# A change to a kernel

A Trainium2 kernel in raw Bass. Each change is traced through the code before it is run; then its result is given, and at the end why.

## The inputs

From the reference program:

~~~python
D_MODEL = 1024
BATCH = 1
SEQ = 256
DEPTH = 1
ROPE_THETA = 10000.0
NORM_EPS = 1e-6
Q_BLOCK = 128
MLA_HEADS = 8
MLA_NOPE_DIM = 64
MLA_ROPE_DIM = 32
MLA_QK_DIM = MLA_NOPE_DIM + MLA_ROPE_DIM
MLA_V_DIM = 64
MLA_Q_LORA = 768
MLA_KV_LORA = 256
MLA_WIDTH = MLA_HEADS * MLA_V_DIM
DIFF_HEADS = 4
DIFF_HEAD_DIM = 64
DIFF_V_DIM = 2 * DIFF_HEAD_DIM
DIFF_WIDTH = DIFF_HEADS * DIFF_V_DIM
N_BRANCHES = 2
IN_WIDTH = MLA_Q_LORA + MLA_KV_LORA + MLA_ROPE_DIM + 3 * DIFF_WIDTH + N_BRANCHES * D_MODEL
N_EXPERTS = 32
TOP_K = 4
D_EXPERT = D_MODEL
SWIGLU_ALPHA = 1.702
SWIGLU_LIMIT = 7.0
kernel_name = 'hybrid_mla_diffattn_gated_moe'
~~~

The reference program's inputs, by name, type and shape:

~~~text
x: float32 [1, 256, 1024]
attn_norm: float32 [1, 1024]
w_in: float32 [1, 1024, 4640]
mla_q_lat_norm: float32 [1, 768]
mla_kv_lat_norm: float32 [1, 256]
mla_w_uq: float32 [1, 768, 768]
mla_w_ukv: float32 [1, 256, 1024]
mla_q_norm: float32 [1, 96]
mla_k_norm: float32 [1, 96]
diff_q_norm: float32 [1, 64]
diff_k_norm: float32 [1, 64]
diff_lambda_q1: float32 [1, 64]
diff_lambda_k1: float32 [1, 64]
diff_lambda_q2: float32 [1, 64]
diff_lambda_k2: float32 [1, 64]
diff_subln: float32 [1, 128]
w_branch_mla: float32 [1, 512, 1024]
w_branch_diff: float32 [1, 512, 1024]
w_out: float32 [1, 1024, 1024]
ffn_norm: float32 [1, 1024]
w_router: float32 [1, 1024, 32]
b_router: float32 [1, 32]
w_mlp1: float32 [1, 32, 1024, 2048]
b_mlp1: float32 [1, 32, 2048]
w_mlp2: float32 [1, 32, 1024, 1024]
b_mlp2: float32 [1, 32, 1024]
~~~

## The kernel

This version passes the check below. Parts that the changes do not touch are left out, as marked.

~~~python
import math
from contextlib import ExitStack
import numpy as np
import concourse.bass as bass
from concourse import mybir
F32 = mybir.dt.float32
F32R = mybir.dt.float32r
I32 = mybir.dt.int32
ALU = mybir.AluOpType
ACT = mybir.ActivationFunctionType
AX = mybir.AxisListType
P = 128
SEQ, D = 256, 1024
NM = SEQ // P
KD = D // P
EPS = 1e-6
HA, NOPE, ROPE_A, VA = 8, 64, 32, 64
QK_A = NOPE + ROPE_A
Q_LORA, KV_LORA = 768, 256
KQ, KKV = Q_LORA // P, KV_LORA // P
HD, DD = 4, 64
SUB, DV = 2 * HD, 2 * DD
WA, WD = HA * VA, HD * DV
LAMBDA_INIT = 0.8 - 0.6 * math.exp(-0.3 * 0)
E, TOP_K, F = 32, 4, D
ALPHA, LIMIT = 1.702, 7.0
SLOTS = 64
ROUNDS = SEQ // SLOTS
PAIRS = E // 2
JOBS = ROUNDS * PAIRS
COLS = ROUNDS * E + 2
O_Q, O_KV = 0, Q_LORA
O_DQ = Q_LORA + KV_LORA + ROPE_A
O_DK, O_DV, O_GATE = O_DQ + WD, O_DQ + 2 * WD, O_DQ + 3 * WD
KVW = KV_LORA + ROPE_A
HALF = 512
RING, SLOT = 12, 2048
HEAD_RING = 8
BUFFERS = RING - 1 - HEAD_RING
HEAD_HOMES, HI_HOMES = (0, 1, 2, 3, 6, 7, 8, 9), (4, 5, 10)
DOUBLE, QUAD = 2 * SLOT, 4 * SLOT
EXTRA = 2
WIDE = RING // 2 + EXTRA
QUADS = WIDE // 2
ONCE = (46, 47, 59)
WIDE_FROM = 22
FRONT_PAIRS = 5
UP_HALVED = (6, 7)
QUARTER = HALF // 2
UNITS = ((0, 0), (1, 0), (0, 1), (1, 1), (2, 0), (2, 1), (3, 0), (3, 1))
Y_BANKS, SCATTER_BANKS = (4, 5, 6, 7), ((0, 1), (2, 3), (0, 1), (4, 5))
STORES = 6
WARM = 11
FIRST_PARTS, FIRST_BANKS = (range(2), range(2, 6), range(6, KD)), (6, 7, 5)
JOB_CHUNKS = 3 * KD // 2
CYCLE = 2 * JOB_CHUNKS
FRONT, LAST = FRONT_PAIRS * JOB_CHUNKS, (PAIRS - FRONT_PAIRS) // 2
assert CYCLE % WIDE == 0 and ONCE[2] == FRONT - 1 and FRONT_PAIRS + 2 * LAST + 1 == PAIRS
BIG = 1e30
QKA_ORDER = (0, 4, 1, 5, 2, 6, 3, 7)
SENTINEL = 3e38
FAR = 1024.0
def head_chunks():
    out = []
    for c0, n in ((O_Q, Q_LORA // 2), (O_Q + Q_LORA // 2, Q_LORA // 2), (O_KV, KVW), (O_DQ, WD), (O_DK, WD)):
        out += [("w_in", k, KD // 2, c0, n) for k in (0, KD // 2)]
    out += [("w_uq", k, 2, 0, HA * QK_A) for k in range(0, KQ, 2)]
    out += [("w_ukv", 0, KKV, 0, HA * (NOPE + VA))]
    out += [("w_in", k, KD // 2, O_DV, WD) for k in (0, KD // 2)]
    for g in range(2 * D // HALF):
        out += [("w_in", k, KD // 2, O_GATE + g * HALF, HALF) for k in (0, KD // 2)]
    out += [("w_bd", 0, WD // P, h * HALF, HALF) for h in range(2)]
    out += [("w_ba", 0, WA // P, h * HALF, HALF) for h in range(2)]
    out += [("w_out", k, KD // 2, h * HALF, HALF) for h in range(2) for k in (0, KD // 2)]
    return out
HEAD = head_chunks()
NHEAD = len(HEAD)
FREE_AT = NHEAD - 6, NHEAD - 4, NHEAD - 3, NHEAD - 2, NHEAD, NHEAD
HALF_FREE = {3: NHEAD - 5, 4: NHEAD - 4, 5: NHEAD - 3, 6: NHEAD - 1}
SPLIT = [n for n, c in enumerate(HEAD) if c[0] not in ("w_uq", "w_ukv")]
def ring_place(n):
    return n - NHEAD - sum(c < n - NHEAD for c in ONCE)
def slot_of(n):
    if n - NHEAD in ONCE:
        return WIDE + ONCE.index(n - NHEAD)
    return ring_place(n) % WIDE
HALVED = [n for n in range(NHEAD, NHEAD + FRONT)
          if n - NHEAD not in ONCE and (slot_of(n) in HALF_FREE and ring_place(n) < WIDE or WIDE <= ring_place(n) < WIDE + 4)]
def in_quad(n):
    return WIDE_FROM <= n - NHEAD and n - NHEAD not in ONCE and (n ^ 1) - NHEAD not in ONCE
def transfers(s, end):
    return sum(2 if n in HALVED else 0 if in_quad(n) and n % 2 else 1 for n in range(NHEAD, end) if slot_of(n) == s)
def lap_of(n):
    return transfers(slot_of(n), n + 1)
QUAD_0 = (slot_of(NHEAD + FRONT - 2) // 2 + 1) % QUADS
assert NHEAD % 2 == 0 and all(slot_of(n) % 2 == n % 2 for n in range(NHEAD, NHEAD + FRONT - 1) if n - NHEAD not in ONCE)
def first_laps(s):
    return transfers(s, NHEAD + FRONT)
def quad_slot(at):
    return 2 * ((QUAD_0 + at) % QUADS)
def quad_lap(at):
    return first_laps(quad_slot(at)) + (QUAD_0 + at) // QUADS + (1 if (QUAD_0 + at) % QUADS >= QUAD_0 else 0)
def end_slot(c):
    return quad_slot(c // 2) + c % 2
SPLIT_AT = (JOB_CHUNKS + KD) // 2
def split_lap():
    return first_laps(quad_slot(SPLIT_AT) + 1) + 1
def end_lap(c):
    if c % 2 == 0:
        return quad_lap(c // 2) + JOB_CHUNKS // QUADS * LAST
    splits = LAST if end_slot(c) == quad_slot(SPLIT_AT) + 1 else 0
    return first_laps(end_slot(c)) + splits + sum(end_slot(i) == end_slot(c) for i in range(c + 1))
UP = [n for n, c in enumerate(HEAD) if c[0] in ("w_uq", "w_ukv")]
HEAD_AT = [P * sum(nk * cols for _, _, nk, _, cols in HEAD[:n]) for n in range(NHEAD)]
def chunk_index(matrix, k, c0):
    return next(n for n, (w, k0, nk, c, _) in enumerate(HEAD) if (w, c) == (matrix, c0) and k0 <= k < k0 + nk)
def build(nc, x, x_turned, g_turned, q_lat_norm, kv_lat_norm, b1, b2, head_w, expert_q, last_q, rows, out):
    ctx = ExitStack()
    with ctx:
        def sb(name, cols, dt=F32, parts=P):
            return ctx.enter_context(nc.sbuf_tensor(name, [parts, cols], dt))
        sems = {}
        def sem(name):
            if name not in sems:
                sems[name] = ctx.enter_context(nc.semaphore(name))
            return sems[name]
        with nc.sbuf_tensor("ring_s", [P, RING * SLOT], F32R) as ring_s, \
             nc.sbuf_tensor("feat_s", [P, KD * SEQ], F32R) as feat_s, \
# ... lines 129 to 133 left out
        feat_r = sb("feat_r", KD * SEQ)
# ... lines 135 to 141 left out
        qkT_r = sb("qkT_r", 2 * HA * SEQ)
# ... lines 143 to 146 left out
        partial = late_r[:, DOUBLE + 3 * HALF - SEQ:]
# ... lines 148 to 151 left out
        acc = v3(acc_r[:], NM)
# ... lines 153 to 183 left out
        ident, before, ones = sb("ident", P), sb("before", P), sb("ones", P)
# ... lines 185 to 203 left out
        weightT = sb("weightT", SEQ, parts=2 * E)
        fullest = sb("fullest", 2)
        fullest_i = sb("fullest_i", 1, I32)
# ... lines 207 to 214 left out
        def head_slot(n, cols=SLOT):
            s = HEAD_HOMES[n % HEAD_RING]
            return ring[:, s * SLOT:s * SLOT + cols]
# ... lines 218 to 222 left out
        def split_views(n):
            _, _, nk, _, cols = HEAD[n]
            lo = HEAD_HOMES[n % HEAD_RING] * SLOT
            lo = ring_s[:, lo:lo + nk * cols]
            if n == NHEAD - 2:
                return tok_s[:, 0:nk * cols], lo
            hi = HI_HOMES[(n if n < NHEAD - 2 else n - 2) % BUFFERS] * SLOT
            return ring_s[:, hi:hi + nk * cols], lo
# ... lines 231 to 246 left out
        def _(sp):
            for n, (_, _, nk, _, cols) in enumerate(HEAD):
                src = head_w[HEAD_AT[n]:HEAD_AT[n] + P * nk * cols].rearrange("(p n) -> p n", p=P)
                if n < 2:
                    for q in range(2):
                        c = slice(q * 2 * SEQ, (q + 1) * 2 * SEQ)
                        if n == 0:
                            sp.dma_start(tok_r[:, c], x_turned[:, c]).then_inc(sem(f"xT_landed{q}"), 16)
                        c = slice(q * 2 * cols, (q + 1) * 2 * cols)
                        sp.dma_start(head_slot(n, nk * cols)[:, c], src[:, c])\
                          .then_inc(head_landed[n] if q else sem(f"first_landed{n}"), 16)
                    if n == 0:
                        sp.dma_start(tok_r[:, 4 * SEQ:], x_turned[:, 4 * SEQ:]).then_inc(sem("xT_landed2"), 16)
                    continue
                if 4 <= n < 4 + NM:
                    sp.dma_start(acc[:, n - 4], x[(n - 4) * P:(n - 3) * P, :]).then_inc(sem(f"x_landed{n - 4}"), 16)
# ... lines 263 to 269 left out
                sp.dma_start(head_slot(n, nk * cols), src).then_inc(head_landed[n % HEAD_RING], 16)
            def load_half(n, a):
                pair, c = (n - NHEAD) // JOB_CHUNKS, (n - NHEAD) % JOB_CHUNKS
                part = slice(c % 2 * DOUBLE + a * SLOT, c % 2 * DOUBLE + (a + 1) * SLOT)
                sp.dma_start(slot(n)[:, a * SLOT:(a + 1) * SLOT], expert_q[pair, c // 2, :, part])\
                  .then_inc(landed[slot_of(n)], 16)
            firsts = [n for n in range(NHEAD, NHEAD + FRONT) if n - NHEAD not in ONCE]
            for n in firsts:
                place, s_ = ring_place(n), slot_of(n)
                if in_quad(n):
                    if n % 2 == 0:
                        pair, c = (n - NHEAD) // JOB_CHUNKS, (n - NHEAD) % JOB_CHUNKS
                        last = next(i for i in range(NHEAD, n) if i - NHEAD not in ONCE and ring_place(i) == place + 1 - WIDE)
                        sp.wait_ge(ring_used, last + 1)
                        home = pool_r[:, 0:QUAD] if s_ == 0 else ring[:, (s_ - EXTRA) * DOUBLE:(s_ - EXTRA) * DOUBLE + QUAD]
                        sp.dma_start(home, expert_q[pair, c // 2]).then_inc(landed[s_], 16)
                    continue
                if place >= WIDE:
                    before_n = next(i for i in range(NHEAD, n) if i - NHEAD not in ONCE and ring_place(i) == place - WIDE)
                    if n in HALVED:
                        sp.wait_ge(sem("half_used"), place - WIDE + 1)
                        load_half(n, 0)
                    sp.wait_ge(ring_used, before_n + 1)
                elif s_ == 0:
                    sp.wait_ge(sem("valued"), HD + HA // 2)
                elif s_ == 1:
                    sp.wait_ge(sem("qka_turned"), HA)
                    sp.wait_ge(sem("featT_ready"), 4)
                else:
                    if n in HALVED:
                        sp.wait_ge(ring_used, HALF_FREE[s_])
                        load_half(n, 0)
                    sp.wait_ge(ring_used, FREE_AT[s_ - EXTRA])
                if n in HALVED:
                    load_half(n, 1)
                else:
                    load_expert_chunk(sp, n, (n - NHEAD) % JOB_CHUNKS, (n - NHEAD) // JOB_CHUNKS)
            def load_pair(i, pair, cycle):
                for c in range(0, JOB_CHUNKS, 2):
                    at = (i * JOB_CHUNKS + c) // 2
                    sp.wait_ge(ring_used, CYCLE * cycle + NHEAD + FRONT + 2 * at + 1 - WIDE + 1)
                    if at == SPLIT_AT:
                        sp.dma_start(quad(at)[:, 0:DOUBLE], expert_q[pair, c // 2, :, 0:DOUBLE]).then_inc(landed[quad_slot(at)], 16)
                        sp.dma_start(quad(at)[:, DOUBLE:], expert_q[pair, c // 2, :, DOUBLE:]).then_inc(landed[quad_slot(at) + 1], 16)
                    else:
                        sp.dma_start(quad(at), expert_q[pair, c // 2]).then_inc(landed[quad_slot(at)], 16)
            with sp.Fori(0, LAST) as j:
                for i in range(2):
                    load_pair(i, FRONT_PAIRS + 2 * j + i, j)
            def end_home(c):
                return quad(c // 2)[:, c % 2 * DOUBLE:(c % 2 + 1) * DOUBLE]
            for c in range(KD):
                sp.wait_ge(ring_used, NHEAD + FRONT + CYCLE * LAST + c - WIDE + 1)
                at = c % 2 * DOUBLE
                if c in UP_HALVED:
                    sp.dma_start(end_home(c)[:, 0:SLOT], expert_q[PAIRS - 1, c // 2, :, at:at + SLOT])\
                      .then_inc(sem(f"up_landed{c}"), 16)
                    sp.dma_start(end_home(c)[:, SLOT:], expert_q[PAIRS - 1, c // 2, :, at + SLOT:at + DOUBLE])\
                      .then_inc(landed[end_slot(c)], 16)
                else:
                    sp.dma_start(end_home(c), expert_q[PAIRS - 1, c // 2, :, at:at + DOUBLE]).then_inc(landed[end_slot(c)], 16)
            for u, (q, part) in enumerate(UNITS):
                c = KD + u // 2
                home = end_home(c)[:, u % 2 * SLOT:(u % 2 + 1) * SLOT]
                if u % 2 == 0:
                    sp.wait_ge(ring_used, NHEAD + FRONT + CYCLE * LAST + c - WIDE + 1)
                if u < len(UNITS) - 1:
                    sp.dma_start(home, last_q[q, part]).then_inc(unit_landed[u], 16)
                else:
                    for a in range(2):
                        cols = slice(a * SLOT // 2, (a + 1) * SLOT // 2)
                        sp.dma_start(home[:, cols], last_q[q, part, :, cols]).then_inc(unit_landed[u + a], 16)
            sp.wait_ge(sem("counted"), 1)
            most = sp.value_load(fullest_i[0:1, 0:1], min_val=0, max_val=SEQ)
            for q, cols in ((1, slice(0, HALF)), (2, slice(HALF, HALF + QUARTER)), (3, slice(HALF + QUARTER, D))):
                for m in range(NM):
                    sp.wait_ge(sem("quarter_added"), NM * q + m + 1)
                    sp.dma_start(out[m * P:(m + 1) * P, cols], acc[:, m, cols]).then_inc(sem("stored"), 16)
            sp.wait_ge(sem("stored"), 16 * STORES)
            with sp.If(most > SLOTS):
                for c in range(KD, JOB_CHUNKS, 2):
                    sp.sem_inc(landed[end_slot(c)], 16)
                with sp.Fori(1, ROUNDS) as r:
                    with sp.If(most > r * SLOTS):
                        with sp.Fori(0, PAIRS // 2) as j:
                            load_pair(1, 2 * j, r * (PAIRS // 2) + j - (FRONT_PAIRS + 1) // 2)
                            load_pair(0, 2 * j + 1, r * (PAIRS // 2) + j - FRONT_PAIRS // 2)
                        sp.wait_ge(sem("rounds_added"), r)
                        for m in range(NM):
                            sp.dma_start(out[m * P:(m + 1) * P, :], acc[:, m]).then_inc(sem("stored"), 16)
                        sp.wait_ge(sem("stored"), 16 * STORES + 16 * NM * r)
                        sp.sem_inc(sem("round_steps"), 1)
        @block.gpsimd
        def _(pool):
            pool.memset(ones[:], 1.0).then_inc(sem("const_set"), 1)
            pool.memset(ident[:], 0.0).then_inc(sem("const_set"), 1)
            pool.memset(before[:], 1.0).then_inc(sem("const_set"), 1)
            pool.memset(mask, 0.0).then_inc(sem("const_set"), 1)
            pool.memset(eye[:], 0.0).then_inc(sem("const_set"), 1)
            pool.memset(eps[:], EPS).then_inc(sem("const_set"), 1)
            pool.memset(weight[:], 0.0).then_inc(sem("const_set"), 1)
            pool.memset(fold[:], 0.0).then_inc(sem("const_set"), 1)
            pool.wait_ge(sem("const_set"), 8)
            pool.affine_select(out=ident[:], in_=ident[:], compare_op=ALU.not_equal, fill=1.0, base=0,
                               pattern=[[-1, P]], channel_multiplier=1).then_inc(sem("ident_ready"), 1)
            for c in (0, 2 * P):
                pool.affine_select(out=mask[:, c:c + P], in_=mask[:, c:c + P], compare_op=ALU.is_ge, fill=-BIG,
                                   base=0, pattern=[[-1, P]], channel_multiplier=1).then_inc(sem("tables_ready"), 1)
            pool.affine_select(out=before[:], in_=before[:], compare_op=ALU.is_gt, fill=0.0, base=0,
                               pattern=[[1, P]], channel_multiplier=-1).then_inc(sem("tables_ready"), 1)
            for q in range(4):
                pool.affine_select(out=fold[:], in_=fold[:], compare_op=ALU.not_equal, fill=1.0, base=-E * q,
                                   pattern=[[-1, E]], channel_multiplier=1).then_inc(sem("const_set"), 1)
                pool.wait_ge(sem("const_set"), 9 + q)
            pool.tensor_copy(v3(eye[:, 0:ROUNDS * E], ROUNDS), fold[:].unsqueeze(1).broadcast_to([P, ROUNDS, E]))\
                .then_inc(sem("tables_ready"), 1)
            pool.iota(iota[:], pattern=[[1, SLOTS]], base=int(FAR), channel_multiplier=0,
                      allow_small_or_imprecise_dtypes=True).then_inc(sem("tables_ready"), 1)
            def gained_tables(out, gains, h, width, rot, tab0):
                half = rot // 2
                g1, g2 = (gains[:, (h + 1) * width - o:(h + 1) * width - o + half] for o in (rot, half))
                cos, sin = tab_v[:, :, tab0:tab0 + half], tab_v[:, :, tab0 + half:tab0 + rot]
                for j, (t, g) in enumerate(((cos, g1), (sin, g2), (cos, g2), (sin, g1))):
                    pool.tensor_tensor(out[:, :, h, j, :], t, g.unsqueeze(1).broadcast_to([P, NM, half]), ALU.mult)\
                        .then_inc(sem("tables_ready"), 1)
            pool.wait_ge(sem("small_landed"), 16)
            for h in range(2):
                gained_tables(rope_d, g_qkd, h, DD, DD, ROPE_A)
            for h in range(2):
                gained_tables(rope_a, g_qka, h, QK_A, ROPE_A, 0)
            pool.tensor_tensor(nope_gain, g_qka[:, 0:NOPE], g_qka[:, QK_A:QK_A + NOPE], ALU.mult)\
                .then_inc(sem("tables_ready"), 1)
            quarter = ROPE_A // 2
            def turned_parts(m):
                return [gate_r[:, m * D + i * 2 * HA * quarter:m * D + (i + 1) * 2 * HA * quarter] for i in range(4)]
            pool.wait_ge(sem("k_copied"), 6)
            pool.wait_ge(sem("unit_copied"), 22)
            pool.wait_ge(sem("qkd_ready"), 4 * NM)
            pool.wait_ge(sem("tables_ready"), TABLES)
            for m in range(NM):
                t4 = qka[:, m].rearrange("p (h n) d -> p h n d", h=2)
                x1, x2 = t4[:, :, :, NOPE:NOPE + quarter], t4[:, :, :, NOPE + quarter:]
                for j, (dst, x_) in enumerate(zip(turned_parts(m), (x1, x2, x2, x1))):
                    pool.tensor_tensor(dst.rearrange("p (h n d) -> p h n d", h=2, n=HA), x_,
                                       rope_a[:, m, :, j, :].unsqueeze(2).broadcast_to([P, 2, HA, quarter]), ALU.mult)\
                        .then_inc(sem("qka_rotated"), 1)
            for m in range(NM):
                pool.wait_ge(sem("qka_squared"), m + 1)
                pool.wait_ge(sem("qka_rotated"), 4 * m + 4)
                t4 = qka[:, m]
                a, b, c, d = (v3(t, 2 * HA) for t in turned_parts(m))
                pool.tensor_tensor(t4[:, :, NOPE:NOPE + quarter], a, b, ALU.subtract).then_inc(sem("qka_scaled"), 1)
                pool.tensor_tensor(t4[:, :, NOPE + quarter:], c, d, ALU.add).then_inc(sem("qka_scaled"), 1)
# ... lines 423 to 437 left out
        def _(pe):
            def turn(dst, src, rows=P):
                return pe.transpose(dst, src, ident[0:rows, 0:rows])
            def split_part(banks, n, ks, ms=range(NM)):
                name, k0, nk, _, cols = HEAD[n]
# ... lines 443 to 447 left out
                for m in ms:
                    for k in ks:
                        for left, right in ((0, hi), (0, lo), (1, hi)):
                            mm = pe.matmul(banks[m][:, 0:cols], featT[left][:, first + k, m * P:(m + 1) * P], right[:, k - k0, :],
# ... lines 452 to 471 left out
            def first_part(n, ks, hi_sem, hi_count, lo_sem, lo_count):
                banks, cols = unit(0), HEAD[n][4]
# ... lines 474 to 476 left out
                for left, right in ((0, hi), (1, hi), (0, lo)):
# ... lines 478 to 481 left out
                    for k in ks:
                        for m in range(NM):
                            mm = pe.matmul(banks[m][:, 0:cols], featT[left][:, k, m * P:(m + 1) * P],
# ... lines 485 to 578 left out
            def pair_values(i):
# ... lines 580 to 583 left out
                for kt, c in ((0, slice(0, SEQ)), (1, slice(P, SEQ))):
# ... lines 585 to 696 left out
            def h_turn(h, m):
                pe.wait_ge(sem("h_ready"), 2 * h + m + 1)
                for i in range(4):
                    k = 4 * h + i
                    mm = turn(bank[4 + 2 * h + m][:, i * P:(i + 1) * P], acc[:, m, k * P:(k + 1) * P])
# ... lines 702 to 732 left out
            def last_quarter(chunk, ks, a):
                pe.wait_ge(sem("lo_ready"), 2 * SPLIT.index(chunk))
                hi, lo = (v3(v, HEAD[chunk][2]) for v in split_views(chunk))
                cols = slice(a * HALF // 2, (a + 1) * HALF // 2)
                for k in ks:
                    for left, right in ((0, hi), (0, lo), (1, hi)):
                        mm = pe.matmul(bank[1 if a else 3][:, 0:HALF // 2], featT[left][:, k, P:], right[:, k - HEAD[chunk][1], cols],
# ... lines 740 to 750 left out
            part_logits(0, slice(0, SEQ))
# ... lines 752 to 763 left out
            for a in range(2):
                pe.wait_ge(sem("h_ready"), 4 + a)
                for i in range(2):
                    k = 4 + 2 * a + i
                    mm = turn(bank[7 - a][:, i * P:(i + 1) * P], acc[:, 1, k * P:(k + 1) * P])
                mm.then_inc(sem("t_turned"), 1)
            pe.wait_ge(sem("tT_copied"), 5)
            part_logits(1, slice(P, SEQ)).then_inc(sem("partials"), 1)
# ... lines 772 to 788 left out
            def weights_turn():
                pe.wait_ge(sem("placed"), NM + 2 * NM * (ROUNDS - 1) + 1)
                for m in range(NM):
                    mm = turn(bank[2][0:2 * E, SEQ + m * P:SEQ + (m + 1) * P], weight_v[:, m, 0:2 * E])
# ... lines 793 to 891 left out
                    for k in range(KD):
                        if first and f == 0:
                            if k in (1, 4):
                                first_gather(1, range(4, 6) if k == 1 else range(6, KD))
                            if k in (0, 2, 6):
                                pe.wait_ge(sem("xT_copied"), (0, 2, 6).index(k) + 1)
                        elif f == 0 and k % 4 == 0:
                            pe.wait_ge(sem("xT_copied"), 2 * j + k // 4 + 2)
                        c = (f * KD + k) // 2
                        if end and c in UP_HALVED and k % 2 == 0:
                            pe.wait_ge(sem(f"up_landed{c}"), 16)
                            two = end_block(c)
                        elif k % 2 == 0 or end and c in UP_HALVED:
                            two = pair_arrive(i, cycle, c, end)
                        w = two.rearrange("p (k e g n) -> p k e g n", k=2, e=2, g=2)[:, k % 2]
                        late = first
                        for g, b in enumerate((bank[2 * f], bank[2 * f + 1])):
                            for e in range(2):
                                mm = pe.matmul(b[e * SLOTS:(e + 1) * SLOTS, :], xT[:, k, e * SLOTS:(e + 1) * SLOTS],
                                               w[:, e, g, :], start=(late and k == 0), stop=(k == KD - 1),
                                               skip_group_check=True)
                        if k % 2:
                            mm.then_inc(ring_used, 1)
                        elif first and f == 0:
                            mm.then_inc(sem("half_used"), 1)
                        if late and k == (1 if f else 5):
                            pe.wait_ge(sem("b1_landed"), 16)
                            start_u(f, j, False)
                        if f == 1 and k == 5:
                            pe.wait_ge(sem("act_ready0"), j + 1)
                            turn_act(0)
                if end:
                    end_down(j)
                    return
                for c in range(4):
                    h = c // 2
                    if h == 0:
                        pe.wait_ge(sem(f"aT_copied{c}"), j + 1)
                    four = pair_arrive(i, cycle, 8 + c, again=not ahead)
                    w = four.rearrange("p (k e n) -> p k e n", k=4, e=2)
                    for q in range(4):
                        k = 4 * (c % 2) + q
                        for e in range(2):
                            mm = pe.matmul(bank[4 + h][e * SLOTS:(e + 1) * SLOTS, :],
                                           aT[k // 4][:, k % 4, e * SLOTS:(e + 1) * SLOTS], w[:, q, e, :],
                                           start=(k == 0), stop=(k == KD - 1), skip_group_check=True)
                        if c == 2 and q == 3:
                            mm.then_inc(ring_used, 1)
                            pe.wait_ge(sem("gatedT_copied"), j + 1)
                            if ahead:
                                pe.wait_ge(sem("xT_copied"), 2 * j + 5)
                            if second:
                                pe.wait_ge(sem("weightT_steps"), 2)
                            scatter(0, j, second)
                    if c != 2:
                        mm.then_inc(ring_used, 1)
                    if c == 0:
                        pe.wait_ge(sem("act_ready1"), j + 1)
                        turn_act(1)
                        gated_turn(j)
                        if first:
                            count_tokens()
                        if second:
                            weights_turn()
                        if ahead:
                            pe.wait_ge(sem("onehot_ready"), j + 2)
                            gather(0)
                if ahead:
                    pe.wait_ge(sem("acc_added"), 4 * j + 2)
                    start_u(0, j + 1)
                if first:
                    pe.wait_ge(sem("counted"), 1)
                scatter(1, j, second)
# ... lines 965 to 975 stand in the diff
                with pe.Fori(1, ROUNDS) as r:
                    with pe.If(most > r * SLOTS):
                        with pe.Fori(0, PAIRS // 2) as j:
                            pair(1, r * (PAIRS // 2) + j - (FRONT_PAIRS + 1) // 2, ahead=False)
                            pair(0, r * (PAIRS // 2) + j - FRONT_PAIRS // 2, ahead=False)
        @block.scalar
        def _(act):
            act.dma_start(g_col[:], g_turned).then_inc(sem("gain_landed"), 16)
            def x_hi(k):
                act.activation(featT[0][:, k], xT_raw[:, k], ACT.Copy, scale=g_col[:, k:k + 1]).then_inc(sem("x_hi"), 1)
            def x_square(m):
                act.wait_ge(sem(f"x_landed{m}"), 16)
                act.activation(qkd_r[:, m * D:(m + 1) * D], acc[:, m], ACT.Square, accum_out=ssq[:, m:m + 1])\
                   .then_inc(sem("x_squared"), 1)
            def chunk_hi(n, halves=1):
                if n:
                    act.wait_ge(head_landed[n % HEAD_RING], 16 * (n // HEAD_RING + 1))
                if n == NHEAD - 2:
                    act.wait_ge(sem("merged_turned"), 2 * NM)
                elif n >= BUFFERS:
                    act.wait_ge(ring_used, (n if n < NHEAD - 2 else n - 2 + BUFFERS) - BUFFERS + 1)
                _, _, nk, _, cols = HEAD[n]
                for a in range(halves):
                    c = slice(a * nk * cols // halves, (a + 1) * nk * cols // halves)
                    ins = act.copy(split_views(n)[0][:, c], head_slot(n, nk * cols)[:, c])
                    if a == halves - 1:
                        ins.then_inc(sem("hi_ready"), 1)
                    else:
                        ins.then_inc(sem("first_hi"), 1)
            def split_hi(i, halves=1):
                chunk_hi(SPLIT[i], halves)
            act.wait_ge(sem("const_set"), 8)
            act.activation(ssq[:, 63:64], eps[:], ACT.Copy)
            act.wait_ge(sem("gain_landed"), 16)
            hi, raw = split_views(0)[0], head_slot(0, HEAD[0][2] * HEAD[0][4])
            def first_hi(k):
                c = slice(k * HEAD[0][4], (k + 1) * HEAD[0][4])
                act.copy(hi[:, c], raw[:, c]).then_inc(sem("first_hi"), 1)
            def second_hi(q):
                c = slice(q * 2 * HEAD[1][4], (q + 1) * 2 * HEAD[1][4])
                act.copy(split_views(1)[0][:, c], head_slot(1, HEAD[1][2] * HEAD[1][4])[:, c])\
                   .then_inc(sem("hi_ready" if q else "first_hi"), 1)
            for q in range(2):
                act.wait_ge(sem(f"xT_landed{q}"), 16)
                x_hi(2 * q)
                x_hi(2 * q + 1)
                act.wait_ge(head_landed[0] if q else sem("first_landed0"), 16)
                first_hi(2 * q)
                first_hi(2 * q + 1)
            act.wait_ge(sem("xT_landed2"), 16)
            x_hi(4)
            x_hi(5)
            act.wait_ge(sem("first_landed1"), 16)
            second_hi(0)
            x_hi(6)
            x_hi(7)
            act.wait_ge(head_landed[1], 16)
            second_hi(1)
            split_hi(2, 2)
            split_hi(3)
            x_square(0)
            x_square(1)
            split_hi(4)
            act.wait_ge(sem("x_squared"), NM)
            act.activation(ssq[:, 0:NM], ssq[:, 0:NM], ACT.Sqrt, bias=eps[:], scale=1.0 / D).then_inc(sem("x_norm_steps"), 1)
            act.wait_ge(sem("x_norm_steps"), 2)
            def project_copy(u, m, dst, n):
                act.activation(dst, bank[2 * (u % 4) + m][:, 0:n], ACT.Copy, scale=rstd[:, m:m + 1])\
                   .then_inc(sem("unit_copied"), 1)
            for u, c0 in enumerate((O_Q, O_Q + Q_LORA // 2, O_KV)):
                if u:
                    split_hi(2 * u + 3)
                act.wait_ge(ring_used, chunk_index("w_in", 4, c0) + 1)
# ... lines 1049 to 1256 left out
            def last_square(a):
                act.wait_ge(sem("h_ready"), 4 + a)
                act.wait_ge(sem("h_squared"), 3 + a)
                act.activation(spare[:, NM * P:NM * P + HALF // 2], acc[:, 1, HALF + a * HALF // 2:HALF + (a + 1) * HALF // 2],
                               ACT.Square, accum_out=ssq[:, 53:54] if a else ssq[:, 60:61]).then_inc(sem("h_squared"), 1)
            def h_square(h, m):
# ... lines 1263 to 1265 left out
                act.activation(spare[:, NM * P:NM * P + HALF], acc[:, m, h * HALF:(h + 1) * HALF],
# ... lines 1267 to 1272 left out
            def t_scale(m):
# ... lines 1274 to 1276 left out
                act.activation(t_sb[:, m], acc[:, m], ACT.Copy, scale=rstd[:, 54 + m:55 + m]).then_inc(sem("t_scaled"), 1)
# ... lines 1278 to 1294 left out
            def pair(j, first=False, second=False, end=False):
# ... lines 1296 to 1306 left out
                act.copy(gatedT, bank[2][:, 0:SEQ]).then_inc(sem("gatedT_copied"), 1)
                if second:
                    act.copy(weightT[:], bank[2][0:2 * E, SEQ:]).then_inc(sem("weightT_steps"), 1)
# ... lines 1310 to 1328 left out
            most = act.value_load(fullest_i[0:1, 0:1], min_val=0, max_val=SEQ)
            with act.If(most > SLOTS):
                act.sem_inc(sem("y_copied0"), 1)
                with act.Fori(1, ROUNDS) as r:
                    with act.If(most > r * SLOTS):
# ... lines 1334 to 1336 left out
        def _(dve):
# ... lines 1338 to 1344 left out
            def split_lo(i, halves=(0, 1)):
                n = SPLIT[i]
                _, _, nk, _, cols = HEAD[n]
# ... lines 1348 to 1352 left out
                for a in halves:
                    c = slice(a * nk * cols // 2, (a + 1) * nk * cols // 2)
                    tt(lo[:, c], head_slot(n, nk * cols)[:, c], hi[:, c], ALU.subtract).then_inc(sem("lo_ready"), 1)
# ... lines 1356 to 1395 left out
            def up_lo(i):
                n = UP[i]
                _, _, nk, _, cols = HEAD[n]
                hi, lo = split_views(n)
                dve.wait_ge(sem("hi_ready"), n)
                tt(lo, head_slot(n, nk * cols), hi, ALU.subtract).then_inc(sem("up_ready"), 1)
# ... lines 1402 to 1485 left out
            def pair_out(i):
                dve.wait_ge(sem("valued"), HD + i + 1)
                dve.tensor_copy(o_aT[:, i, :], bank[4 + i % 2][:, 0:SEQ]).then_inc(sem("headed"), 1)
# ... lines 1489 to 1594 left out
            def h_add(h, m):
                c = slice(h * HALF, (h + 1) * HALF)
                tt(acc[:, m, c], bank[2 * h + m][:], acc[:, m, c], ALU.add).then_inc(sem("h_ready"), 1)
# ... lines 1598 to 1645 left out
            for a in range(2):
# ... lines 1647 to 1651 left out
                tt(acc[:, 1, c], bank[1 if a else 3][:, 0:HALF // 2], acc[:, 1, c], ALU.add).then_inc(sem("h_ready"), 1)
# ... lines 1653 to 1664 left out
            for m in range(NM):
                dve.wait_ge(sem("router_exped"), m + 1)
                link(tt(expd_v[:, m], expd_v[:, m], chosen_v[:, m], ALU.mult))
                link(dve.tensor_reduce(gsum[:, m:m + 1], expd_v[:, m], AX.X, ALU.add))
                link(dve.reciprocal(grec[:, m:m + 1], gsum[:, m:m + 1]))
                ts(weight_v[:, m, 0:E], expd_v[:, m], grec[:, m:m + 1], None, ALU.mult).then_inc(sem("weights_ready"), 1)
            def onehots(j):
                for m in range(NM):
                    ins = tt(onehot[:, m], iota_b, spread(place_v[:, m, bass.ds(2 * j, 2)]), ALU.is_equal)
                return ins
            def picks(j):
                return dve.tensor_copy(pick, spread(eye[:, bass.ds(2 * j, 2)]))
            def pair(j, first=False, ahead=True, again=False, end=False):
                if again:
                    xT_copy(j, 6)
                dve.wait_ge(sem("onehot_ready"), j + 1)
                if first:
                    dve.wait_ge(sem("weights_ready"), NM)
                else:
                    dve.wait_ge(sem("gated_turned"), j)
                for m in range(NM):
                    ins = tt(gated[:, m], onehot[:, m], spread(weight_v[:, m, bass.ds(2 * j, 2)]), ALU.mult)
                ins.then_inc(sem("gated_ready"), 1)
                dve.wait_ge(sem("gathered"), 2 * j + 3)
                dve.wait_ge(sem("gated_ready"), j + 1)
                onehots(j + 1).then_inc(sem("onehot_ready"), 1)
                for f in range(2):
                    dve.wait_ge(ring_used, JOB_CHUNKS * j + NHEAD + KD // 2 * (f + 1))
                    if f == 1:
                        dve.wait_ge(sem("act_turned0"), j + 1)
                    elif not first:
                        dve.wait_ge(sem("act_turned1"), j)
                    ts(glu, bank[2 * f][:], LIMIT, None, ALU.min).then_inc(sem(f"glu_ready{f}"), 1)
                    ts(lin, bank[2 * f + 1][:], LIMIT, -LIMIT, ALU.min, ALU.max).then_inc(sem(f"lin_ready{f}"), 1)
                    dve.wait_ge(sem(f"glu_ready{f}"), j + 1)
                    dve.wait_ge(sem(f"lin_ready{f}"), 2 * j + 1)
                    stt(lin, lin, 1.0, glu, ALU.add, ALU.mult).then_inc(sem(f"lin_ready{f}"), 1)
                    dve.wait_ge(sem(f"lin_ready{f}"), 2 * j + 2)
                    dve.wait_ge(sem(f"sig_ready{f}"), j + 1)
                    tt(act_out, lin, sig, ALU.mult).then_inc(sem(f"act_ready{f}"), 1)
                picks(j + 1).then_inc(sem("pick_ready"), 1)
                if first:
                    dve.wait_ge(sem("counts"), 1)
                    link(dve.tensor_reduce(fullest[:, 0:1], bank[3][:, 0:E], AX.X, ALU.max))
                    dve.tensor_copy(fullest_i[:], fullest[:, 0:1]).then_inc(sem("counted"), 1)
                if ahead:
                    xT_copy(j + 1, 0)
                if end:
                    for q in range(4):
                        for m in range(NM):
                            dve.wait_ge(sem("quarter_scattered"), NM * q + m + 1)
                            a = acc[:, m, q * QUARTER:(q + 1) * QUARTER]
                            tt(a, bank[SCATTER_BANKS[q][m]][:, 0:QUARTER], a, ALU.add).then_inc(sem("quarter_added"), 1)
                    return
                for i in range(2 * NM):
                    h, m = i // NM, i % NM
                    if i == 2:
                        dve.wait_ge(ring_used, JOB_CHUNKS * j + NHEAD + JOB_CHUNKS)
                        dve.tensor_copy(y_sb[:, HALF:], bank[5][:]).then_inc(sem("y_copied1"), 1)
                    dve.wait_ge(sem("scattered"), 4 * j + i + 1)
                    a = acc[:, m, h * HALF:(h + 1) * HALF]
                    tt(a, bank[i][:], a, ALU.add).then_inc(sem("acc_added"), 1)
            pair(0, first=True)
            dve.memset(place_v[:, :, ROUNDS * E:], 0.0).then_inc(sem("placed"), 1)
            for m in range(NM):
                for r in range(1, ROUNDS):
                    ts(place_v[:, m, r * E:(r + 1) * E], place_v[:, m, 0:E], -float(SLOTS * r), None, ALU.add)\
                        .then_inc(sem("placed"), 1)
                    dve.tensor_copy(weight_v[:, m, r * E:(r + 1) * E], weight_v[:, m, 0:E]).then_inc(sem("placed"), 1)
            dve.wait_ge(sem("placed"), NM + 2 * NM * (ROUNDS - 1) + 1)
            with dve.Fori(1, PAIRS - 1) as j:
                pair(j)
            pair(PAIRS - 1, ahead=False, end=True)
            dve.wait_ge(sem("quarter_added"), 4 * NM)
            most = dve.value_load(fullest_i[0:1, 0:1], min_val=0, max_val=SEQ)
            with dve.If(most > SLOTS):
                dve.sem_inc(sem("acc_added"), 2 * NM)
                dve.sem_inc(sem("y_copied1"), 1)
                with dve.Fori(1, ROUNDS) as r:
                    with dve.If(most > r * SLOTS):
                        dve.wait_ge(sem("stored"), 16 * STORES + 16 * NM * (r - 1))
                        dve.sem_inc(sem("round_steps"), 1)
                        with dve.Fori(0, PAIRS) as p_:
                            pair(r * PAIRS + p_, ahead=False, again=True)
                        dve.wait_ge(sem("acc_added"), 4 * PAIRS * (r + 1))
                        dve.sem_inc(sem("rounds_added"), 1)
TABLES = 5 + 17
ROW_PARTS = (NM * (ROPE_A + DD), 2 * DD, 2 * QK_A, 4 * DD, DV, E, KD * E, KD)
def rope_tables():
    cols = []
    for dim in (ROPE_A, DD):
        inv = (1.0 / (np.float32(10000.0) ** (np.arange(0, dim, 2, dtype=np.float32) / np.float32(dim)))).astype(np.float32)
        ang = np.arange(SEQ, dtype=np.float32)[:, None] * inv[None, :]
        cols += [np.cos(ang).astype(np.float32), np.sin(ang).astype(np.float32)]
    tabs = np.concatenate(cols, axis=1)
    return np.ascontiguousarray(tabs.reshape(NM, P, -1).transpose(1, 0, 2).reshape(P, -1))
def head_weights(by_name):
    parts = []
    for name, k0, nk, c0, cols in HEAD:
        block = by_name[name][k0 * P:(k0 + nk) * P, c0:c0 + cols]
        parts.append(block.reshape(nk, P, cols).transpose(1, 0, 2).reshape(-1))
    return np.concatenate(parts)
def expert_weights(w1, w2):
    up = w1.reshape(PAIRS, 2, KD, P, 2, 2, HALF).transpose(0, 5, 2, 3, 1, 4, 6).reshape(PAIRS, 2 * KD, P, SLOT)
    down = w2.reshape(PAIRS, 2, 2, 4, P, 2, HALF).transpose(0, 5, 2, 4, 3, 1, 6).reshape(PAIRS, 4, P, DOUBLE)
    up = up.reshape(PAIRS, KD, 2, P, SLOT).transpose(0, 1, 3, 2, 4).reshape(PAIRS, KD, P, DOUBLE)
    both = np.concatenate([up, down], axis=1)
    quads = both.reshape(PAIRS, JOB_CHUNKS // 2, 2, P, DOUBLE).transpose(0, 1, 3, 2, 4)
    return quads.reshape(PAIRS, JOB_CHUNKS // 2, P, QUAD)
def last_down(w2):
    blocks = w2[-2:].reshape(2, 2, 4, P, 4, QUARTER).transpose(4, 1, 3, 2, 0, 5)
    return np.ascontiguousarray(blocks).reshape(4, 2, P, SLOT)
def row_params(a):
    rows = np.concatenate([a["diff_q_norm"], a["diff_k_norm"], a["mla_q_norm"], a["mla_k_norm"], a["diff_lambda_q1"],
                           a["diff_lambda_q2"], a["diff_lambda_k1"], a["diff_lambda_k2"], a["diff_subln"], a["b_router"]])
    w_rt = a["w_router"].reshape(KD, P, E).transpose(1, 0, 2).reshape(P, KD * E)
    g_ffn = a["ffn_norm"].reshape(KD, P).T
    return np.ascontiguousarray(np.concatenate([rope_tables(), np.broadcast_to(rows, (P, rows.size)), w_rt, g_ffn], axis=1))
def kernel(**inputs):
    import concourse.bacc as _bacc
    from concourse.bass_utils import run_bass_kernel_spmd as _run
    nc = _bacc.Bacc("TRN2", target_bir_lowering=False, num_devices=1, dynamic_dma_scratch_size=1024)
    a = {name: np.ascontiguousarray(value)[0] for name, value in inputs.items()}
    laid = {"x": a["x"],
            "x_turned": np.ascontiguousarray(a["x"].reshape(SEQ, KD, P).transpose(2, 1, 0)).reshape(P, KD * SEQ),
            "g_turned": np.ascontiguousarray(np.concatenate([a["attn_norm"], a["diff_subln"]]).reshape(KD + 1, P).T)}
    laid |= {name: a[name] for name in ("mla_q_lat_norm", "mla_kv_lat_norm", "b_mlp1", "b_mlp2")}
    laid["head_w"] = head_weights({"w_in": a["w_in"], "w_uq": a["mla_w_uq"], "w_ukv": a["mla_w_ukv"],
                                   "w_bd": a["w_branch_diff"], "w_ba": a["w_branch_mla"], "w_out": a["w_out"]})
    laid["expert_q"] = expert_weights(a["w_mlp1"], a["w_mlp2"])
    laid["last_q"] = last_down(a["w_mlp2"])
    laid["b_mlp1"] = np.ascontiguousarray(a["b_mlp1"].reshape(E, 4, HALF).transpose(1, 0, 2)).reshape(4 * E, HALF)
    laid["b_mlp2"] = np.ascontiguousarray(a["b_mlp2"].reshape(E, 2, 2, HALF // 2).transpose(2, 1, 0, 3)).reshape(2, 2 * E, HALF // 2)
    laid["rows"] = row_params(a)
    arrays = {f"in_{name}": value for name, value in laid.items()}
    args = [nc.dram_tensor(f"in_{name}", value.shape, F32, kind="ExternalInput").ap() for name, value in laid.items()]
    out = nc.dram_tensor("out_h", [SEQ, D], F32, kind="ExternalOutput").ap()
    build(nc, *args, out)
    r = _run(nc, [arrays], core_ids=[0])
    return r.results[0]["out_h"].reshape(1, SEQ, D)
~~~

## The check

Each version is built for the chip and then run in the instruction-level simulator with its race detector on. The run must end, and the outputs must be finite and agree with the reference within bounds. A version can fail by a data race, a semaphore race, a deadlock, NaN or inf, wrong values, a read of memory that it has not written, or a refusal by the build. The simulator fills memory that was never written with NaN and refuses most reads of bytes that still belong to an earlier tile.

## Change 1, to the kernel above

~~~diff
--- before.py
+++ after.py
@@ -965,11 +965,12 @@
             pair(0, None, first=True)
             for i in range(1, FRONT_PAIRS):
                 pair(i, None, second=(i == FRONT_PAIRS - 1))
+            most = pe.value_load(fullest_i[0:1, 0:1], min_val=0, max_val=SEQ)
             with pe.Fori(0, LAST) as j:
                 pair(0, j)
                 pair(1, j)
             pair(0, LAST, ahead=False, end=True)
-            most = pe.value_load(fullest_i[0:1, 0:1], min_val=0, max_val=SEQ)
+            pe.wait_ge(sem("stored"), 16 * (STORES - NM))
             with pe.If(most > SLOTS):
                 pe.sem_inc(sem("scattered"), 2 * NM)
                 pe.wait_ge(sem("quarter_added"), 4 * NM)
~~~

### Trace

1. The diff has two places, both on PE's queue.
 - `most = pe.value_load(fullest_i[0:1, 0:1], ...)` moves from after the end pair to before `pe.Fori(0, LAST)`. It touches `fullest_i` (SBUF, int32) and a PE register.
 - `pe.wait_ge(sem("stored"), 16 * (STORES - NM))` is new, between `pair(0, LAST, ahead=False, end=True)` and `pe.If(most > SLOTS)`. It touches the semaphore `stored`, with value 16 * (6 - 2) = 64.

2. Does the earlier load read `fullest_i` before it is written? DVE writes it in `pair(0, first=True)`: `dve.tensor_copy(fullest_i[:], fullest[:, 0:1]).then_inc(sem("counted"), 1)`. PE's own first pair contains `if first: pe.wait_ge(sem("counted"), 1)` ahead of `scatter(1, j, second)`. That pair precedes the four pairs i = 1..4 and then the moved load. The increment sits on the copy itself, so the bytes have landed. No later printed line writes `fullest_i`. The read is ordered.

3. Does the register keep its meaning through the loop? `most` is a loaded value, and the loop runs j = 0..LAST-1 with LAST = (16 - 5) // 2 = 5. None of the printed lines in the loop rewrites `most`. It is then used in `pe.If(most > SLOTS)` and `pe.If(most > r * SLOTS)`, as before. The value is the same number, since the counting happens once. The operand and range are unchanged, so legality is unchanged.

4. Can the new wait hang? SP issues the stores unconditionally: three column groups q = 1, 2, 3 by m = 0, 1, each `.then_inc(sem("stored"), 16)`. That is six DMAs, 96 in total. They need `quarter_added` at 3, 4, 5, 6, 7 and 8, which DVE raises in its end pair from `quarter_scattered`. PE issues the end pair, including `end_down(j)`, before the new wait. Nothing in the stores depends on PE passing that wait. Value 64 is reached, so there is no deadlock here.

5. Which increments meet 64? SP's queue is: wait 3, store; wait 4, store; wait 5, store; wait 6, store; wait 7, store; wait 8, store; then `sp.wait_ge(sem("stored"), 16 * STORES)`. Between stores SP waits only on DVE's adds, never on an earlier store's completion. Stores 5 and 6 can therefore be in flight while stores 1 to 4 are unfinished.

6. Does the shared queue order the completions? The Trainium skill's DMA page states that completion is not FIFO per issuing engine, that each participating engine posts its own +1, and that two DMAs in flight on one semaphore can fill each other's count. So 64 may be four whole stores, or parts of all six, for instance 16 + 16 + 12 + 8 + 8 + 4. The stores also differ in size (512, 128 and 384 columns). The wait names no particular set of increments.

7. Is the ambiguity new? SP's own wait is at 96, the full count, so it needs every increment. In the rounds, SP's `16 * STORES + 16 * NM * r` and DVE's `16 * STORES + 16 * NM * (r - 1)` each equal everything issued until then. Elsewhere separate semaphores are used for neighbouring DMAs: `x_landed{m}`, `unit_landed[u + a]`, `up_landed{c}`. The wait at 64 is the only printed one below the full sum of DMAs that can be in flight together.

8. Does any data depend on it? PE after the wait does `sem_inc(sem("scattered"), 2 * NM)` and then waits for `quarter_added` at 8, which still guards what follows. `acc` and `out` gain no new access, so no data race and no wrong value comes from an early pass. The fault is confined to the semaphore.

9. Weighing: the moved load closes through `counted`, and the hang suspicion closes through SP's unconditional stores. What stands is the partial count on `stored`, met by whichever of 96 increments arrive first. The order of DVE's adds spaces the stores in time but does not order their completions. The forecast is a semaphore race reported at the new wait; a pass is left only if the detector takes one queue's DMAs as completing in order.

Verdict before the run: it fails with a semaphore race (chance of passing: 23 in 100).

### Result

The version failed with a semaphore race.

~~~text
SemaphoreRace: PE (I-3241) waits for semaphore $138 stored >= 64, which can be met by SP (I-373) (incremented it to 16), SP (I-375) (incremented it to 32), SP (I-377) (incremented it to 48), SP (I-379) (incremented it to 64) and also by SP (I-377) (incremented it to 48), SP (I-379) (incremented it to 64), SP (I-381) (incremented it to 80), SP (I-383) (incremented it to 96): on hardware the wait may pass after either.
~~~

## Trying a fix

Steps 5 to 7 found it: PE (I-3241) waits for `stored` >= 64, met by SP's stores I-373 to I-379 or I-377 to I-383. The repair must count all six increments, as SP's own wait for `16 * STORES` does; that also covers the four stores intended.

~~~diff
--- before.py
+++ after.py
@@ -971,5 +971,5 @@
                 pair(1, j)
             pair(0, LAST, ahead=False, end=True)
-            pe.wait_ge(sem("stored"), 16 * (STORES - NM))
+            pe.wait_ge(sem("stored"), 16 * STORES)
             with pe.If(most > SLOTS):
                 pe.sem_inc(sem("scattered"), 2 * NM)
~~~

At 96 PE needs every increment of the six unconditional stores, so no other subset meets the wait. Later increments follow SP's own wait for 96, and so come after those counted. The stores need DVE's adds, fed by the end pair that PE has already issued, so no hang follows. The earlier load remains ordered by `counted`; the small risk left is its register living through the loop, or a fault that the first report hid. Chance of passing: 93 in 100.

The patched version passed the check.

The run confirms that `16 * STORES` removes the ambiguity and that the moved load passes with it; the patched version was not run on a chip. That the end pair feeds DVE's adds rests on the left-out lines of `end_down`; the run, which ended, bears out that no hang follows. The wait adds more order than the change asked for: PE now also awaits the two `q` = 3 stores, so their overlap with PE's next steps is given up. "The repair must count all six increments" is too strong: a semaphore of their own for the first four stores would make 64 definite as well.

## Why change 1 failed

The rule stands in the Trainium skill's DMA page: DMAs in flight on one semaphore can fill each other's count, and completion is not FIFO per issuing engine. Before the change no printed line of PE waited on `stored`. SP's wait for 96 needed every increment, and the printed waits in the rounds each took in all that had been issued.

On a chip the wait may pass early, but in the printed lines PE then steps `scattered` and waits for `quarter_added` before it runs the rounds, so harm to data is not shown.

The trace in hindsight. The forecast was right, and steps 5 and 6 decided it. Step 6 has two sizes wrong: with `QUARTER = HALF // 2` the three column groups are 512, 256 and 256 columns, not 512, 128 and 384; the argument does not depend on it. Step 7 overreaches with "the only printed one below the full sum of DMAs that can be in flight together". Its line that separate semaphores are used elsewhere is also too wide: both halves from `load_half` increment the same `landed[slot_of(n)]`. Head loads share `head_landed[n % HEAD_RING]`, and `act.wait_ge(head_landed[n % HEAD_RING], 16 * (n // HEAD_RING + 1))` is, before the last lap, below that semaphore's full sum; whether its loads overlap rests on left-out lines, so the superlative was unproved. The result settles step 9's doubt: the checker does not take the increments of `stored` by one queue's DMAs as landing in order when it judges this wait. Step 8's claim that no data depends on the wait was not tested by any run and partly rests on left-out lines. The moved load of step 2 remains in the patched version.

To carry over. When a wait is added on a semaphore that several DMAs increment, check that every increment it does not count is ordered after the wait or after all the increments it counts; otherwise the value identifies no particular transfers, even on one queue.
